# A change to a kernel

A Trainium2 kernel in raw Bass. Each change is traced through the code before it is run; then its result is given, and at the end why.

## The inputs

From the reference program:

~~~python
D_MODEL = 1024
BATCH = 1
SEQ = 1024
DEPTH = 1
N_META = 16
EPS = 1e-6
ATT_HEADS = 8
Q_LORA = 384
KV_LORA = 256
QK_NOPE = 128
QK_ROPE = 64
V_HEAD = 128
ROPE_THETA = 10000.0
ATT_WIDTH = ATT_HEADS * V_HEAD
Q_BLOCK = 128
SSM_HEADS = 16
SSM_HEAD_DIM = 64
SSM_WIDTH = SSM_HEADS * SSM_HEAD_DIM
SSM_GROUPS = 2
SSM_HEADS_PER_GROUP = SSM_HEADS // SSM_GROUPS
SSM_STATE = 128
CONV_K = 4
CHUNK = 128
CONV_DIM = SSM_WIDTH + 2 * SSM_GROUPS * SSM_STATE
MIX_WIDTH = ATT_WIDTH + SSM_WIDTH
D_FF = 4 * D_MODEL
IN_SPLITS = (Q_LORA, KV_LORA, QK_ROPE, SSM_WIDTH, CONV_DIM, SSM_HEADS)
IN_WIDTH = sum(IN_SPLITS)
IN_OFFSETS = tuple(int(v) for v in np.cumsum(IN_SPLITS)[:-1])
kernel_name = "hymba_mla_ssd_sandwich_layer"
_drawn_inputs = setup_inputs
def setup_inputs(seed: int = 0) -> dict:
    key = jax.random.key(seed)
    ks = jax.random.split(key, 24)
    f32 = jnp.float32
    def nrm(k, shape, fan_in):
        return jax.random.normal(k, shape, f32) * (fan_in ** -0.5)
    def gain(k, shape):
        return 1.0 + 0.05 * jax.random.normal(k, shape, f32)
    dt0 = jnp.exp(jax.random.uniform(ks[10], (DEPTH, SSM_HEADS), f32) * (jnp.log(0.1) - jnp.log(0.001)) + jnp.log(0.001))
    return {
        "x": jax.random.normal(ks[0], (BATCH, SEQ, D_MODEL), f32),
        "meta_tokens": jax.random.normal(ks[1], (N_META, D_MODEL), f32),
        "norm_mix_pre": gain(ks[2], (DEPTH, D_MODEL)),
        "w_in": nrm(ks[3], (DEPTH, D_MODEL, IN_WIDTH), D_MODEL),
        "q_a_norm": gain(ks[4], (DEPTH, Q_LORA)),
        "w_q_up": nrm(ks[5], (DEPTH, Q_LORA, ATT_HEADS * (QK_NOPE + QK_ROPE)), Q_LORA),
        "kv_a_norm": gain(ks[6], (DEPTH, KV_LORA)),
        "w_kv_up": nrm(ks[7], (DEPTH, KV_LORA, ATT_HEADS * (QK_NOPE + V_HEAD)), KV_LORA),
        "conv_w": nrm(ks[8], (DEPTH, CONV_K, CONV_DIM), CONV_K),
        "conv_b": 0.01 * jax.random.normal(ks[9], (DEPTH, CONV_DIM), f32),
        "dt_bias": dt0 + jnp.log(-jnp.expm1(-dt0)),
        "a_log": jnp.log(jax.random.uniform(ks[11], (DEPTH, SSM_HEADS), f32, 1.0, 16.0)),
        "d_skip": gain(ks[12], (DEPTH, SSM_HEADS)),
        "ssm_norm": gain(ks[13], (DEPTH, SSM_WIDTH)),
        "w_out": nrm(ks[14], (DEPTH, MIX_WIDTH, D_MODEL), MIX_WIDTH),
        "norm_mix_post": gain(ks[15], (DEPTH, D_MODEL)),
        "norm_mlp_pre": gain(ks[16], (DEPTH, D_MODEL)),
        "w_mlp_up": nrm(ks[17], (DEPTH, D_MODEL, D_FF), D_MODEL),
        "w_mlp_down": nrm(ks[18], (DEPTH, D_FF, D_MODEL), D_FF),
        "norm_mlp_post": gain(ks[19], (DEPTH, D_MODEL)),
    }
def setup_inputs(seed=0):
    import zlib
    import numpy as np
    out = dict(_drawn_inputs(seed))
    spreads = {}
    factors = {'q_a_norm': 8.0, 'kv_a_norm': 8.0, 'conv_b': 39.329, 'd_skip': 8.0, 'ssm_norm': 8.0}
    for name, (base, spread) in spreads.items():
        noise = np.random.default_rng([zlib.crc32(name.encode()), seed]).standard_normal(out[name].shape)
        drawn = base * np.exp(spread * noise) if base else spread * noise
        out[name] = __import__('jax').numpy.asarray(drawn.astype(out[name].dtype))
    for name, factor in factors.items():
        out[name] = (out[name] * factor).astype(out[name].dtype)
    return out
~~~

## The kernel

This version passes the check below. Parts that the changes do not touch are left out, as marked.

~~~python
import numpy as np
import concourse.bass as bass
from concourse import mybir
F32 = mybir.dt.float32
F32R = mybir.dt.float32r
BF16 = mybir.dt.bfloat16
ALU = mybir.AluOpType
ACT = mybir.ActivationFunctionType
AX = mybir.AxisListType
P = 128
D = 1024
SEQ = 1024
# ... lines 13 to 29 left out
class Sems:
# ... lines 31 to 40 left out
    def share(self, first, second):
        for n in first:
            self(n)
        for a, b in zip(first, second):
# ... lines 45 to 66 left out
F_TILES = ("A11", "A12", "A21", "A22", "S1", "S2", "S3", "S4")
F_KEPT = ("A11", "A12", "A22", "S1", "S2", "S3", "S4")
# ... lines 69 to 73 left out
    k.nc, k.io, k.sem, m = nc, io, Sems(nc), Map(nc)
# ... lines 75 to 127 left out
    hi, lo = k.whi[:, slot, 0:width], k.wlo[:, slot, 0:width]
# ... lines 129 to 153 left out
        a, hi, lo = (x[:, :, :].rearrange("p a b -> p (a b)") for x in (src, *dst))
# ... lines 155 to 159 left out
    a, hi, lo = (x[:, :, :, :].rearrange("p a u b -> p (a u b)") for x in (k.wv_f, *k.wv))
# ... lines 161 to 165 left out
    nc, sem, m, ps, io = k.nc, k.sem, k.map, k.ps, k.io
# ... lines 167 to 431 left out
x_tstep x_tlo x_thi x_sum x_raw x_q0 x_q1 x_dlo x_plo x_kept x_hi v_up v_sq v_relu v_landed3 v_landed2 v_landed1 v_landed0 v_hi
# ... lines 433 to 454 left out
    nc, sem, m, ps, io, hT = k.nc, k.sem, k.map, k.ps, k.io, k.hT
# ... lines 456 to 550 left out
            eng.wait_ge(sem("cq_done"), NT)
        elif c == 4:
            eng.wait_ge(sem("ck_done"), NT + 1)
# ... lines 554 to 707 left out
            mm.then_inc(sem("cq_done"), 1)
# ... lines 709 to 722 left out
            mm.then_inc(sem("ck_done"), 1)
# ... lines 724 to 760 left out
                pe.wait_ge(sem("ck_scaled"), NT + 1)
# ... lines 762 to 982 left out
            dve.wait_ge(sem("cq_done"), t + 1)
# ... lines 984 to 994 left out
            dve.wait_ge(sem("ck_done"), t + 1)
# ... lines 996 to 1059 left out
                              ALU.mult).then_inc(sem("ck_scaled"), 1)
# ... lines 1061 to 1201 left out
    hi, lo = (x[:, q % 2, :, :].rearrange("p a b -> p (a b)") for x in k.wl)
    dve.tensor_tensor(lo, k.ps[:, bank, :], hi.bitcast(F32), ALU.subtract).then_inc(k.sem("s_wlo"), 1)
def phase_attend(k):
    nc, sem, m, ps, io = k.nc, k.sem, k.map, k.ps, k.io
# ... lines 1206 to 1252 left out
    def turn_bank(b, i, more=True):
        return (OUT if more else LATE_TURN) if b == NT - 1 and i == NB - 1 else TURN + i % 2
# ... lines 1255 to 1273 left out
    def on_sync(sp):
# ... lines 1275 to 1296 left out
        def pieces(h, first, last):
            for p in list(range(AT[h], AT[h + 1]))[first:last]:
# ... lines 1299 to 1459 left out
    def on_tensor(pe):
        def piece(h, u, n, first=False):
            if n < 2:
                pe.wait_ge(sem("a_cut"), 4 * h + 2 + 2 * n)
            bank = FIRST_BANKS[n] if first else piece_bank(n)
            pbank = ps[:, bank, :]
            if first and bank in FIRST_FREE:
                pe.wait_ge(sem(FIRST_FREE[bank][0]), FIRST_FREE[bank][1])
            if not first and n == 2:
                pe.wait_ge(sem("a_o_lo"), 2 * h)
            elif not first:
# ... lines 1471 to 1498 left out
        def scores(h, u, b, first=False):
            n, s0 = width(b), start(b)
            if b == 0:
                pe.wait_ge(sem("qr_first"), 64) if first else pe.wait_ge(sem("a_qr_in"), 64 * h + 64)
# ... lines 1503 to 1506 left out
            if b >= 2 or not first:
# ... lines 1508 to 1525 left out
        def turn(h, b, more=True):
            pe.wait_ge(sem("a_p"), NT * h + b + 1)
            for i, (_, p0, np_) in of_block(b):
                bank = turn_bank(b, i, more)
# ... lines 1530 to 1571 left out
        def late(h, i, u, more):
            for b in range(3, NT):
                scores(h, u, b)
                if not more and b < 6:
# ... lines 1576 to 1578 left out
                if more and b in (5, 6):
# ... lines 1580 to 1582 left out
                if b == NT - 1 and not more:
# ... lines 1584 to 1632 left out
    def on_scalar(act):
        def high(h, b, more=True):
            for i, (_, p0, np_) in of_block(b):
                act.wait_ge(sem("a_t"), NB * h + i + 1)
                act.activation(pT[0][:, p0:p0 + np_, P * (b % 4):P * (b % 4) + P],
                               ps[:, turn_bank(b, i, more), 0:P * np_].rearrange("p (a b) -> p a b", b=P), ACT.Copy).then_inc(sem("a_t_hi"), 1)
# ... lines 1639 to 1655 left out
        def late(h, i, u, more):
            for b in range(3, NT):
                for n in V_AT.get(b, ())[:1] if u == 0 else ():
                    values(i, n)
                first = b == 6 or (b == 5 and more)
                if first:
                    exp(h, b)
                    if more:
# ... lines 1664 to 1667 left out
                if not first:
# ... lines 1669 to 1671 left out
                if not more:
# ... lines 1673 to 1719 left out
    def on_vector(dve):
# ... lines 1721 to 1735 left out
        def low(h, b, more=True):
            for i, (_, p0, np_) in of_block(b):
                dve.wait_ge(sem("a_t_hi"), NB * h + i + 1)
                hi, lo = (x[:, p0:p0 + np_, P * (b % 4):P * (b % 4) + P] for x in pT)
                dve.tensor_tensor(lo, ps[:, turn_bank(b, i, more), 0:P * np_].rearrange("p (a b) -> p a b", b=P), hi.bitcast(F32),
# ... lines 1741 to 1774 left out
        def late(h, i, u, more):
            for b in range(3, NT):
                if b == NT - 1 and more:
                    normalise(h, b - 1)
                most(h, b)
                if b == NT - 1 and not more:
# ... lines 1781 to 1783 left out
                if b == 6 and not more:
# ... lines 1785 to 1787 left out
                if more and b in (5, 6):
# ... lines 1789 to 1794 left out
                if not more and b != 6:
# ... lines 1796 to 1846 left out
STEPS = 14
SLOTS = 8
def phase_rest(k):
    nc, sem, m, ps, io = k.nc, k.sem, k.map, k.ps, k.io
# ... lines 1851 to 1872 left out
    O_MATS = ({"A12": slot(12), "S2": slot(13), "S3": slot(14), "S4": slot(15), "A11": O_STAGE, "A22": O_STAGE + 4096, "S1": k.o_relu},
              {"A11": o_mats1, "A12": o_mats1 + 4096, "S1": o_mats1 + 8192, "S2": o_mats1 + 12288, "S3": o_mats1 + 16384,
               "S4": O_FB + 6144, "A22": O_FB + 10240})
    mats = [{q: pair(f"w{q}_{u}", [P, 4, P], x)[0] for q, x in O_MATS[u].items()} for u in range(2)]
    sums = [{q: plain(f"r{q}_{u}", [P, 4, P], x + 2048) for q, x in O_MATS[u].items()} for u in range(2)]
    QUARTERS = {"A11": (0, 0), "A12": (0, 1), "A21": (1, 0), "A22": (1, 1)}
    landing = {q: plain(f"land{q}", [P, 4, P], o_landing + 2048 * i) for i, q in enumerate(QUARTERS)}
    first_in = {q: sums[0]["S3" if q == "A21" else q] for q in QUARTERS}
# ... lines 1881 to 1935 left out
    h, o = m.at("m_h", [P, 2, D], F32, o_acc + 320)
    hn, o = m.at("m_hn", [P, 2, D], F32, o)
    assert o == o_early
    early, o = m.at("early", [P, 4, 2, 512], F32R, o_early)
    EARLY = 4
    dt, acum, nacum, dend, cdec = k.dt, k.acum, k.nacum, k.dend, k.cdec
    ss, v, s_, r, t_, bias = k.st
    rg = cdec[:, 0, :]
    W = (k.whi, k.wlo)
    PASSES = ((0, 0), (0, 1), (1, 0))
    heads, by_head = by_heads, per_head
    half = lambda a, g: a[:, 512 * g:512 * g + 512]
    rows = rows_of
    MIXES = [(t, c) for t in range(LAST - 1) for c in range(2)] + [(LAST - 1, 0), (LAST, 0), (LAST - 1, 1), (LAST, 1)]
    nth_mix = {x: i for i, x in enumerate(MIXES)}
    mix_half = {(t, c): 1 - c if (t, c) in ((LAST, 0), (LAST - 1, 1)) else c for t, c in MIXES}
    nth_half = {x: sum(mix_half[y] == mix_half[x] for y in MIXES[:i]) for i, x in enumerate(MIXES)}
    UNITS = [(0, 0), (1, 0), (0, 1), (1, 1)] + [(t, c) for t in range(2, NT - 2) for c in range(2)] + [(NT - 2, 0), (NT - 1, 0), (NT - 2, 1), (NT - 1, 1)]
    unit = {u: i for i, u in enumerate(UNITS)}
    FIRST_MM = {(0, 0): (0, 1), (1, 0): (6, 7), (0, 1): (5, 2), (1, 1): (4, 3)}
    def unit_banks(i):
        return FIRST_MM[UNITS[i]] if i < 4 else ((6, 7), (0, 1))[i % 2]
    FUSED = (0, 1, NT - 2, NT - 1)
    TURN_BANKS = ((2, 3), (4, 5))
    SEG, SIM, MIX = (7, 5), 6, 4
    STATS = [(1, 0), (1, 1), (2, 0), (2, 1)] + [(q, t) for t in range(2, NT - 2) for q in (1, 2)] + [(1, NT - 2), (2, NT - 2), (1, NT - 1), (2, NT - 1)]
    stat = {x: i for i, x in enumerate(STATS)}
    up = io["w_mlp_up"][0].rearrange("(k p) (g n) -> g k p n", p=P, n=GRP)
    down = io["w_mlp_down"][0].rearrange("(g j p) (c n) -> g j c p n", p=P, j=FT, n=512)
    up_q = io["w_mlp_up"][0].rearrange("(i k p) (g e n) -> g e i p k n", i=2, p=P, e=2, n=P)
    down_q = io["w_mlp_down"][0].rearrange("(g j p) (c n) -> g j c p n", j=2, p=P, n=512)
    quarter = lambda x, i, h: x[:, 4 * i:4 * i + 4, 512 * h:512 * h + 512]
    B11, B21, B22 = ([quarter(x, i, h) for x in HM] for i, h in ((0, 0), (1, 0), (1, 1)))
    FIRST = [(0, 0), (1, 0), (2, 0), (3, 0), (2, 1), (3, 1), (0, 1), (1, 1)]
    FIRST_BANK = (6, 7, 0, 1, 2, 3, 4, 5)
    def first_tile(n):
        j, h = FIRST[n]
        return (fb if j // 2 else fa)[:, 2 * h + j % 2, :]
    PRODUCTS = ("A11", "S1", "S2", "S4", "S3", "A12", "A22")
    MOVING = {"A11": B11, "S1": T1, "S2": T2, "S4": B22, "S3": T3, "A12": B21, "A22": T4}
    X, Y, Z, V = 0, 1, 2, 3
    BANK_OF = {"A11": X, "S1": Y, "S2": X, "S4": Y, "S3": X, "A12": Z, "A22": X}
    RESULTS = (("A21", Y, 2), ("A22", V, 1), ("A11", Z, 0), ("A12", X, None))
    FLOW = [(0, "A11"), (0, "A12"), (1, "A11"), (1, "A12")] + [(0, q) for q in ("S1", "S2", "S4", "S3", "A22")]
    FLOW += [(1, q) for q in ("S1", "S2", "S4", "S3")] + [(2, "A11"), (1, "A22")] + [(2, q) for q in PRODUCTS[1:]]
    FLOW += [(i, q) for i in range(3, STEPS) for q in PRODUCTS]
    at_product = {x: UP + n + 1 for n, x in enumerate(FLOW)}
    def sub_end(i):
# ... lines 1984 to 1994 stand in the diff
        return fa[:, F_TILES.index(q), :]
    def sub_bank(i, which):
        return ps[:, 4 * (i % 2) + which, :]
    DOWN = (("A11", "B11"), ("A12", "B21"), ("S2", "T2"), ("S1", "T1"), ("S3", "T3"), ("S4", "B22"), ("A22", "T4"))
    ALL = len(DOWN) * PAIRS
    TOP, LOW = 0, 4
    SUMMED = (2, 4, 5, 6)
    def nth_sum(q):
        return PAIRS * SUMMED.index(q // PAIRS) + q % PAIRS + 1
    def nth_w(q):
        return sum(x // PAIRS != 3 for x in range(q % SLOTS, q + 1, SLOTS))
    def two(x):
        return x.rearrange("p (c n) -> p c n", c=2)
    def whole_row(a, t):
        return a[:, t, :, :].rearrange("p c n -> p (c n)")
    def on_sync(sp):
        def load_xh(t):
            for i in range(2):
                sp.dma_start(xh[t % 2][i][:, :].bitcast(F32), rows(k.d_xh[i], t)).then_inc(sem(f"s_xh_in{t % 2}"), 16)
        def load_xw(t):
            for i in range(2):
                sp.dma_start(xwh[i][:, :].bitcast(F32), rows(k.d_xw[i], t)).then_inc(sem("s_xw_in"), 16)
        def load_skip(t):
            sp.dma_start(y[:, t % 2, :].rearrange("p (k n) -> p k n", n=P), k.d_xT[t]).then_inc(sem(f"s_xD_in{t % 2}"), 16)
        def load_z(t):
            sp.dma_start(zs[:, :].rearrange("p (k n) -> p k n", n=P), k.d_zT[t]).then_inc(sem("s_z_in"), 16)
        def load_bT(t):
            for i in range(2):
                sp.dma_start(bT[i][:, :, :].bitcast(F32), k.d_bt[i][t]).then_inc(sem("s_bT_in"), 16)
        def load_cT(t):
            for i in range(2):
                sp.dma_start(cT[i][:, :, :].bitcast(F32), k.d_ct[i][t]).then_inc(sem("s_cT_in"), 16)
        def load_bt(t):
            for i in range(2):
                sp.dma_start(bt[i][:, :].bitcast(F32), rows(k.d_b[i], t)).then_inc(sem("s_bt_in"), 16)
        def load_tile(src, t):
            for i in range(2):
                sp.dma_start(aT[i][:, (t + 1) % 2, :, :].bitcast(F32), src[i][t]).then_inc(sem(f"s_at_in{t % 2}"), 16)
        def load_ssm(t):
            for a, src in zip(parts_of(t), k.d_ssm):
                sp.dma_start(a.bitcast(F32), src[t]).then_inc(sem(ssm_in(t)[0]), 16)
        def store_mix(t, c):
            sp.wait_ge(sem("s_mixc"), nth_mix[t, c] + 1)
            sp.dma_start(half(rows(k.d_mix, t), c), half(mixs, mix_half[t, c])).then_inc(sem(f"s_mix_sent{mix_half[t, c]}"), 16)
        def store_ssm(t):
            sp.wait_ge(sem("s_glo"), 2 * t + 2)
            for i in range(2):
                sp.dma_start(k.d_ssm[i][t], gT[i][:, :, :].bitcast(F32)).then_inc(sem("s_sent"), 16)
# ... lines 2043 to 2126 left out
        def load_quarter(i, q):
            e, half_k = QUARTERS[q]
            sp.dma_start(unsplit(i, q)[:, :, :], up_q[FIRST_SUB + i, e, half_k]).then_inc(sem("x_q1" if i else "x_q0"), 16)
        next_tile(3)
        next_tile(4)
        for t in range(NT):
# ... lines 2133 to 2136 left out
            if t == LAST:
                sp.wait_ge(sem("v_cut"), HALF - EARLY)
                load_quarter(0, "A11")
                load_quarter(0, "A22")
                sp.wait_ge(sem("m_mm"), len(UNITS))
                load_quarter(0, "A21")
                load_quarter(0, "A12")
            store_h(t)
            if t >= 2:
                next_tile(t + 3)
            if t + 2 < NT:
                if t >= 2:
                    load_mix(t + 2)
                sp.wait_ge(sem("m_hn"), t + 1)
                sp.wait_ge(sem(f"m_sent{t % 2}"), 16 * (t // 2 + 1))
                load_h(t + 2)
            if t == 0:
                up_blocks(0, STAGES)
            if t == NT - 4:
                up_blocks(STAGES, 2 * STAGES)
        def store_tile(g, q, src):
            sp.dma_start(k.d_f[F_KEPT.index(q), g], src).then_inc(sem("f_sent1" if g == 1 else "f_sent"), 16)
        def store_first(n0, n1):
            for n in range(n0, n1):
                j, h = FIRST[n]
                if (j % 2, h) != (0, 1):
                    sp.wait_ge(sem("v_sq"), n + 1)
                    store_tile(j // 2, {(0, 0): "A11", (1, 0): "A12", (1, 1): "A22"}[j % 2, h], first_tile(n))
        def store_sums(g, done):
            for u, q in enumerate(("S1", "S2", "S3", "S4")):
                sp.wait_ge(sem("f_sum"), done + u + 1)
                store_tile(g, q, (fa if g != 1 else fb)[:, F_TILES.index(q), :])
        def down_f(q):
            p, g = q // PAIRS, q % PAIRS
            sp.dma_start(F_RAW[q % SLOTS][:, :], k.d_f[F_KEPT.index(DOWN[p][0]), g]).then_inc(sem(f"f_in{q % SLOTS}"), 16)
        def down_w(q):
            p, g = q // PAIRS, q % PAIRS
            if p == 3:
                return
            j, c = {"B11": (0, 0), "B21": (1, 0), "T2": (1, 1), "T3": (1, 1), "B22": (1, 1), "T4": (1, 0)}[DOWN[p][1]]
            sp.dma_start(W_RAW[q % SLOTS][:, :], down_q[g, j, c]).then_inc(sem(f"w_in{q % SLOTS}"), 16)
        for u in range(2):
            sp.wait_ge(sem(f"m_sent{u}"), 16 * NT // 2)
        sp.wait_ge(sem("m_hn"), NT)
        for q in ("A21", "A22", "A11", "A12"):
            load_quarter(1, q)
        store_first(0, 6)
        store_sums(1, 0)
        store_first(6, 8)
        store_sums(0, 4)
        for i in range(STEPS):
            g = FIRST_SUB + i
            done = UP + 4 * i
# ... lines 2190 to 2197 stand in the diff
                sp.wait_ge(sem("v_up"), at_product[i, "S2"])
                for q in range(4, 6):
                    down_f(q)
                    down_w(q)
                sp.wait_ge(sem("v_up"), at_product[i, "S3"])
                for q in range(6, SLOTS):
                    down_f(q)
# ... lines 2205 to 2216 stand in the diff
            store_tile(g, "S1", ftile("S1"))
            sp.wait_ge(sem("v_sq"), done + 3)
            store_tile(g, "A11", ftile("A11"))
            for u, q in ((1, "S2"), (2, "S3")):
                sp.wait_ge(sem("f_sum"), done + u + 1)
                store_tile(g, q, ftile(q))
            sp.wait_ge(sem("v_sq"), done + 4)
            store_tile(g, "A12", ftile("A12"))
            sp.wait_ge(sem("f_sum"), done + 4)
            store_tile(g, "S4", ftile("S4"))
        for q in range(SLOTS, ALL):
            sp.wait_ge(sem("d_used"), q - SLOTS + 1)
            if q == PAIRS - 2:
                sp.wait_ge(sem("f_sent"), 16 * len(F_KEPT) * (PAIRS - 1))
            down_f(q)
            down_w(q)
            if q == 3 * PAIRS:
                sp.dma_start(e_wrow[:, :], io["norm_mlp_post"][0].partition_broadcast(P)).then_inc(sem("e_w_in"), 16)
                sp.dma_start(e_h[:, :], rows(io["out"][0], LAST)).then_inc(sem("m_h_in0"), 16)
            g = q - SLOTS
            if g < PAIRS:
                sp.dma_start(t1buf[:, g, :], down_q[g, 0, 0]).then_inc(sem(f"t_in{g // 8}"), 16)
                sp.dma_start(b12buf[:, g, :], down_q[g, 0, 1]).then_inc(sem(f"t_in{g // 8}"), 16)
        for c in (1, 0):
            sp.wait_ge(sem("e_half"), 2 - c)
            sp.dma_start(half(rows(io["out"][0], LAST), c), c_low[:, 3, c, :]).then_inc(sem("m_sent0"), 16)
        sp.wait_ge(sem("e_sent"), 16 * LAST)
        sp.wait_ge(sem("m_sent0"), 16 * NT // 2 + 32)
    def on_gpsimd(pool):
        def gate(t, g):
            part = half(y[:, t % 2, :], g)
            pool.wait_ge(sem("s_y1"), 4 * t + 2 * g + 2)
            pool.wait_ge(sem("s_t1"), t + 1)
            pool.tensor_tensor(part, part, half(t1, g), ALU.add).then_inc(sem("s_ya"), 1)
            pool.wait_ge(sem("s_ya"), 2 * t + g + 1)
            pool.wait_ge(sem("s_z_in"), 16 * t + 16)
            pool.tensor_tensor(part, part, half(zs, g), ALU.mult).then_inc(sem("s_gz"), 1)
        def chunk(t):
            if t < LAST:
                pool.wait_ge(sem("s_stlo"), t + 1)
                pool.tensor_tensor(heads(state[:, :]), heads(state[:, :]), by_head(cdec[:, t, :]), ALU.mult).then_inc(sem("s_dec"), 1)
            if t:
                gate(t - 1, 1)
            else:
                pool.wait_ge(sem("a_o"), 2 * HEADS)
                for n in range(RING - STAGES, RING):
                    cut_block(pool, k, "u", n, 512, at=WO_ORDER[n])
            gate(t, 0)
            if t == 1:
                for q in range(SH // 4):
                    pool.tensor_tensor(run[1][:, 4 * q:4 * q + 4, :], k.turned[:, 1, :].bitcast(F32).unsqueeze(1).broadcast_to([P, 4, P]),
                                       k.heads[:, 4 * q:4 * q + 4].unsqueeze(2).broadcast_to([P, 4, P]), ALU.mult).then_inc(sem("s_run1"), 1)
        for t in range(NT):
            chunk(t)
        gate(LAST, 1)
        def residual(t):
            pool.wait_ge(sem("m_scaled"), t - 1)
            pool.wait_ge(sem(f"m_h_in{t % 2}"), 16 * (t // 2 + 1))
            pool.tensor_tensor(h[:, t % 2, :], mix[:, t % 2, :], h[:, t % 2, :], ALU.add).then_inc(sem("m_h"), 1)
        def early_cut(n):
            pool.wait_ge(sem(f"v_landed{n % STAGES}"), 16)
            src, hi, lo = k.stage[:, n, :], early[:, n, 0, :], early[:, n, 1, :]
            pool.tensor_tensor(hi, src, k.zero[:, 0:1].broadcast_to([P, 512]), ALU.add).then_inc(sem("e_step"), 1)
            pool.wait_ge(sem("e_step"), n + 1)
            pool.tensor_tensor(lo, src, hi.bitcast(F32), ALU.subtract).then_inc(sem("e_cut"), 1)
        for t in range(2, NT - 2):
            early_cut(t - 2)
            residual(t)
        def weight_sums(i):
            own = sem("x_raw")
            if i:
                pool.wait_ge(sem("x_q1"), 64 * i)
            else:
                pool.wait_ge(sem("x_q0"), 64)
                pool.wait_ge(sem("m_weighted"), len(FUSED))
            if i == 1:
                pool.wait_ge(sem("v_up"), UP)
            if i >= 2:
                pool.wait_ge(sem("v_up"), sub_end(i - 2))
            s1, s2, s3, s4 = (sums[i % 2][q][:, :, :] for q in ("S1", "S2", "S3", "S4"))
            a11, a12, a21, a22 = (unsplit(i, q)[:, :, :] for q in ("A11", "A12", "A21", "A22"))
            pool.tensor_tensor(s1, a21, a22, ALU.add).then_inc(own, 1)
            pool.wait_ge(own, 4 * i + 1)
            pool.tensor_tensor(s2, s1, a11, ALU.subtract).then_inc(own, 1)
            pool.tensor_tensor(s3, a11, a21, ALU.subtract).then_inc(own, 1)
            pool.wait_ge(own, 4 * i + 2)
# ... lines 2303 to 2313 stand in the diff
            pool.wait_ge(sem("v_sq"), count)
            pool.tensor_tensor(at("S1"), at("A21"), at("A22"), ALU.add).then_inc(own, 1)
            pool.wait_ge(own, base + 1)
            pool.tensor_tensor(at("S2"), at("S1"), at("A11"), ALU.subtract).then_inc(own, 1)
            pool.tensor_tensor(at("S3"), at("A11"), at("A21"), ALU.subtract).then_inc(own, 1)
# ... lines 2319 to 2330 stand in the diff
                pool.wait_ge(sem("m_weighted"), len(FUSED))
                pool.wait_ge(sem("m_hn"), NT)
                for n in HEAD_USE[:-1]:
# ... lines 2334 to 2340 stand in the diff
            for g in range(PAIRS // 2 * u, PAIRS // 2 * u + PAIRS // 2):
                pool.tensor_tensor(t1buf[:, g, :], b12buf[:, g, :], t1buf[:, g, :], ALU.subtract).then_inc(sem("d_t1"), 1)
        for p in SUMMED:
            for g in range(PAIRS):
                q = PAIRS * p + g
                w = W_RAW[q % SLOTS][:, :]
                pool.wait_ge(sem(f"w_in{q % SLOTS}"), 16 * nth_w(q))
                if p == 2:
                    pool.wait_ge(sem("d_t1"), g + 1)
                    pool.tensor_tensor(w, w, t1buf[:, g, :], ALU.subtract).then_inc(sem("d_sum"), 1)
                elif p == 4:
                    pool.tensor_tensor(w, w, b12buf[:, g, :], ALU.subtract).then_inc(sem("d_sum"), 1)
                elif p == 5:
                    pool.wait_ge(sem("d_wlo"), 4 * PAIRS)
                    pool.tensor_tensor(t1buf[:, g, :], t1buf[:, g, :], w, ALU.subtract).then_inc(sem("d_sum"), 1)
                else:
                    pool.wait_ge(sem("d_sum"), nth_sum(q - PAIRS))
                    pool.tensor_tensor(w, w, t1buf[:, g, :], ALU.add).then_inc(sem("d_sum"), 1)
        for u in range(2):
            pool.wait_ge(sem(f"m_sent{u}"), 16 * NT // 2)
        for t in range(LAST):
            pool.wait_ge(sem("e_scaled"), t + 1)
            pool.dma_start(rows(io["out"][0], t), whole_row(c_top if t < 4 else c_low, t % 4), accum_op=ALU.add).then_inc(sem("e_sent"), 16)
    def on_tensor(pe):
        def similar(t):
            pe.wait_ge(sem("s_bT_in"), 32 * t + 32)
            pe.wait_ge(sem("s_cT_in"), 32 * t + 32)
            pe.wait_ge(sem("s_wm"), 4 * t)
            if t >= 2:
                squares(t - 2, SIM, 2 * P)
            similar_products(pe, k, SIM)
        def squares(t, bank, at):
            pe.wait_ge(sem("s_sqr"), 2 * t + 2)
            pe.wait_ge(sem("s_one"), 1)
            for g in range(GROUPS):
                mm = pe.matmul(ps[:, bank, at + 2 * g:at + 2 * g + 2], sqs[:, t % 2, g, :], one[:, :], start=True, stop=True)
            mm.then_inc(sem("s_ssq"), 1)
        def decays(t, q):
            bank = SEG[q % 2]
            if 4 * t + q >= 2:
                pe.wait_ge(sem("s_masked"), 4 * t + q - 1)
            if t == 4 and q == 0:
                pe.wait_ge(sem("s_run1"), SH // 4)
            decay_products(pe, k, t, q, bank)
        def along(t):
            pe.wait_ge(sem("s_st"), t + 1)
            along_products(pe, k, t)
        def carried(t):
            pe.wait_ge(sem("s_E"), t + 1)
# ... lines 2390 to 2536 left out
        def product(i, q):
            n = PRODUCTS.index(q)
            bank = sub_bank(i, BANK_OF[q])
            low, made = low_made(i, q)
            pe.wait_ge(sem(low), made)
            if i < 2 and q in ("A11", "S1", "A12"):
                pe.wait_ge(sem("v_sq"), {"A11": (3, 7), "S1": (4, 8), "A12": (5, 7)}[q][i])
            elif q == "A11":
                pe.wait_ge(sem("v_sq"), UP + 4 * (i - 1))
            if i == 0 and q in ("S1", "S2", "S3", "A22"):
                pe.wait_ge(sem("x_tlo"), 2 * ("S1", "S2", "S3", "A22").index(q) + 2)
            if q in ("S2", "S4", "S3"):
                pe.wait_ge(sem("x_kept"), 3 * i + n - 1)
            if q == "A22":
                pe.wait_ge(sem("x_sum"), 3 * i + 2)
            fresh, last = q in ("A11", "S1", "A12"), q in ("S4", "A12", "A22")
            for kk in range(4):
                for a, b in PASSES:
                    mm = pe.matmul(bank, mats[i % 2][q][a][:, kk, :], MOVING[q][b][:, kk, :],
# ... lines 2556 to 2567 left out
        def down_products():
            pe.wait_ge(sem("fresh"), 2)
            for p in range(len(DOWN)):
                if p == 0:
                    pe.wait_ge(sem("v_sq"), UP + 4 * (STEPS - 1))
                elif p == 1:
                    pe.wait_ge(sem("v_sq"), UP + 4 * STEPS)
# ... lines 2575 to 2618 left out
    def on_scalar(act):
# ... lines 2620 to 2737 left out
            for n in range(n0, n1):
                act.wait_ge(sem(f"v_landed{n % STAGES}"), 16 * (n // STAGES + 1))
                act.activation(k.whi[:, n - EARLY, :], k.stage[:, n % STAGES, :], ACT.Copy).then_inc(sem("v_hi"), 1)
        def first_relu(n):
            act.wait_ge(sem("v_up"), n + 1)
            act.activation(first_tile(n), ps[:, FIRST_BANK[n], :], ACT.Relu).then_inc(sem("v_relu"), 1)
        square(1, 0)
        root(1, 0)
        square(1, 1)
        square(2, 0)
        root(1, 1)
        root(2, 0)
        scaled(0)
        square(2, 1)
        root(2, 1)
        scaled(1)
        for t in range(2, NT - 2):
            square(1, t)
            root(1, t)
            high_tile(t - 2)
            square(2, t)
            root(2, t)
            scaled(t)
        high_tile(NT - 4)
        act.wait_ge(sem("m_mm"), unit[NT - 1, 0] + 1)
        up_cuts(EARLY, HALF)
        square(1, NT - 2)
        root(1, NT - 2)
        high_tile(NT - 3)
        square(2, NT - 2)
        root(2, NT - 2)
        scaled(NT - 2)
        square(1, NT - 1)
        root(1, NT - 1)
        square(2, NT - 1)
        root(2, NT - 1)
        scaled(NT - 1)
        def table_high(n, c):
            x, src = TABLES[n]
            act.wait_ge(sem("x_tstep"), 8 + c - 1 if n == 0 else 16)
            if n == 2:
                act.wait_ge(sem("x_tlo"), 2 + c + 1)
            if n == 3:
                act.wait_ge(sem("x_tlo"), c + 1)
            act.activation(x[0][:, 2 * c:2 * c + 2, :], src[:, 2 * c:2 * c + 2, :], ACT.Copy).then_inc(sem("x_thi"), 1)
        def weights_high(i, *names):
            for q in names:
                if i == 1 and q in ("A11", "A12"):
# ... lines 2786 to 2792 stand in the diff
        def kept(i, n):
            act.wait_ge(sem("v_up"), at_product[i, PRODUCTS[n]])
            act.activation(kept_at[:, n, :], sub_bank(i, BANK_OF[PRODUCTS[n]]), ACT.Copy).then_inc(sem("x_kept"), 1)
        def relu(i, n):
            q, bank, with_kept = RESULTS[n]
            if n == 0:
                act.wait_ge(sem("f_sent"), 16 * len(F_KEPT) * (FIRST_SUB + i - 1))
            if with_kept is None:
                act.wait_ge(sem("v_up"), sub_end(i))
            else:
                act.wait_ge(sem("x_sum"), 3 * i + n + 1)
            act.activation(ftile(q), sub_bank(i, bank), ACT.Relu).then_inc(sem("v_relu"), 1)
        def down_high(q):
            s, p, g = q % SLOTS, q // PAIRS, q % PAIRS
            act.wait_ge(sem(f"f_in{s}"), 16 * (q // SLOTS + 1))
            act.activation(F_AT[s][0][:, :], F_RAW[s][:, :], ACT.Copy).then_inc(sem("d_fhi"), 1)
            if p == 3:
                src = t1buf[:, g, :]
            else:
                src = W_RAW[s][:, :]
                if p in SUMMED and p != 5:
                    act.wait_ge(sem("d_sum"), nth_sum(q))
                else:
                    act.wait_ge(sem(f"w_in{s}"), 16 * nth_w(q))
            act.activation(W_AT[s][0][:, :], src, ACT.Copy).then_inc(sem("d_whi"), 1)
        weights_high(0, "A22", "S1", "A11")
        first_relu(0)
        first_relu(1)
        high_tile(NT - 2)
        weights_high(0, "S2", "S3", "A12", "S4")
        first_relu(2)
        high_tile(NT - 1)
        weights_high(1, "A11", "A12")
        for n in range(3, 7):
            first_relu(n)
        act.wait_ge(sem("m_mm"), len(UNITS) + 1)
        for c in range(2):
            table_high(0, c)
        first_relu(7)
        for n in range(1, 4):
            for c in range(2):
                table_high(n, c)
            if n == 1:
                act.wait_ge(sem("f_sent1"), 16 * len(F_KEPT))
            kept(0, n - 1)
        for i in range(STEPS):
            more = i + 1 < STEPS
            if i:
                kept(i, 0)
            if more:
                weights_high(i + 1, *(("A22",) if i == 0 else ("A22", "S1", "A11")))
            if i:
                kept(i, 1)
            if i == 0:
                weights_high(1, "S1", "S2", "S3", "S4")
            elif more:
                weights_high(i + 1, "S2", "S3")
            if i:
                kept(i, 2)
            if more and i:
                weights_high(i + 1, "A12", "S4")
            for n in range(3):
                relu(i, n)
            if not more:
# ... lines 2857 to 2897 left out
    def on_vector(dve):
# ... lines 2899 to 3023 left out
                dve.tensor_tensor(k.wlo[:, n - EARLY, :], k.stage[:, n % STAGES, :], k.whi[:, n - EARLY, :].bitcast(F32), ALU.subtract).then_inc(sem("v_cut"), 1)
        def first_square(n):
            dve.wait_ge(sem("v_relu"), n + 1)
            dve.tensor_tensor(first_tile(n), ps[:, FIRST_BANK[n], :], first_tile(n), ALU.mult).then_inc(sem("v_sq"), 1)
        def whole(i, h, c):
            return [x[:, 4 * i + 2 * c:4 * i + 2 * c + 2, 512 * h:512 * h + 512].bitcast(F32) for x in HM]
        TABLE_STEPS = ((QC, (0, 0), None, ALU.add), (QA, (1, 1), None, ALU.add), (QB, (0, 1), None, ALU.add), (QD, QB, QC, ALU.subtract),
                       (QB, QA, QB, ALU.subtract), (QA, QB, QC, ALU.add), (QC, (1, 0), None, ALU.add), (QC, QC, QA, ALU.subtract))
        def table_step(n):
            dst, a, b, op = TABLE_STEPS[n]
            for c in range(2):
                part = slice(2 * c, 2 * c + 2)
                if n:
                    dve.wait_ge(sem("x_tstep"), 2 * n + c - 1)
                x, y = whole(*a, c) if b is None else (a[:, part, :], b[:, part, :])
                dve.tensor_tensor(dst[:, part, :], x, y, op).then_inc(sem("x_tstep"), 1)
        def table_low(n, c):
            x, src = TABLES[n]
            part = slice(2 * c, 2 * c + 2)
            dve.wait_ge(sem("x_thi"), 2 * n + c + 1)
            dve.tensor_tensor(x[1][:, part, :], src[:, part, :], x[0][:, part, :].bitcast(F32), ALU.subtract).then_inc(sem("x_tlo"), 1)
        def weight_low(i, q):
            dve.wait_ge(sem("x_hi"), 7 * i + highs(i).index(q) + 1)
            hi, lo = mats[i % 2][q]
            dve.tensor_tensor(lo[:, :, :], unsplit(i, q)[:, :, :], hi[:, :, :].bitcast(F32), ALU.subtract).then_inc(sem("x_dlo"), 1)
        def total(i, n):
            q, bank, with_kept = RESULTS[n]
            dve.wait_ge(sem("x_kept"), 3 * i + with_kept + 1)
            dve.wait_ge(sem("v_up"), at_product[i, ("S4", "S3", "A12")[n]])
            dve.tensor_tensor(sub_bank(i, bank), sub_bank(i, X if bank == V else bank), kept_at[:, with_kept, :], ALU.add).then_inc(sem("x_sum"), 1)
        def squared(i, n):
            q, bank, with_kept = RESULTS[n]
            dve.wait_ge(sem("v_relu"), UP + 4 * i + n + 1)
            dve.tensor_tensor(ftile(q), sub_bank(i, bank), ftile(q), ALU.mult).then_inc(sem("v_sq"), 1)
        def summed_tile(i, n):
            dst, a, b, op, need = (("S1", "A21", "A22", ALU.add, 2), ("S2", "S1", "A11", ALU.subtract, 3), ("S3", "A11", "A21", ALU.subtract, 3),
                                   ("S4", "A12", "S2", ALU.subtract, 4))[n]
            dve.wait_ge(sem("v_sq"), UP + 4 * i + need)
            if dst in ("S2", "S4"):
                dve.wait_ge(sem("f_sum"), UP + 4 * i + (1 if dst == "S2" else 2))
            dve.tensor_tensor(ftile(dst), ftile(a), ftile(b), op).then_inc(sem("f_sum"), 1)
        def down_low(q):
            s, p, g = q % SLOTS, q // PAIRS, q % PAIRS
            dve.wait_ge(sem("d_fhi"), q + 1)
            dve.tensor_tensor(F_AT[s][1][:, :], F_RAW[s][:, :], F_AT[s][0][:, :].bitcast(F32), ALU.subtract).then_inc(sem("d_flo"), 1)
            dve.wait_ge(sem("d_whi"), q + 1)
            if p == 5:
                dve.wait_ge(sem("d_sum"), nth_sum(q))
            src = t1buf[:, g, :] if p == 3 else W_RAW[s][:, :]
# ... lines 3073 to 3083 stand in the diff
            total(i, 2)
            squared(i, 2)
            summed_tile(i, 1)
            summed_tile(i, 2)
            if not more:
                dve.wait_ge(sem("fresh"), 2)
                down_low(0)
                down_low(1)
            squared(i, 3)
            summed_tile(i, 3)
        def weighted(t):
            dve.wait_ge(sem("m_add"), unit[t, 1] + 1)
            if t == 0:
                dve.wait_ge(sem("m_w_in"), 16)
            if t >= 2:
                dve.wait_ge(sem("m_turned"), 2 * t - 2)
            dve.tensor_tensor(hn[:, t % 2, :], mix[:, t % 2, :], wrow[:, :], ALU.mult).then_inc(sem("m_weighted"), 1)
        def fused(t):
            i = stat[1, t]
            dve.wait_ge(sem("m_weighted"), FUSED.index(t) + 1)
            dve.wait_ge(sem("m_rs"), 5 * i + 5)
            dve.wait_ge(sem(f"m_h_in{t % 2}"), 16 * (t // 2 + 1))
            if t:
                dve.wait_ge(sem("m_h"), t)
            dve.scalar_tensor_tensor(h[:, t % 2, :], hn[:, t % 2, :], r[:, i:i + 1], h[:, t % 2, :], ALU.mult, ALU.add).then_inc(sem("m_h"), 1)
        add(0)
        add(1)
        add(2)
        add(3)
        weighted(0)
        stats(1, 0)
        fused(0)
        weighted(1)
        stats(1, 1)
        stats(2, 0)
        fused(1)
        add(4)
        stats(2, 1)
        for t in range(2, NT - 2):
            add(unit[t, 1])
            stats(1, t)
            scale(t)
            low_tile(t - 2)
            add(unit[t + 1, 0])
            stats(2, t)
        add(unit[NT - 1, 0])
        low_tile(NT - 4)
        up_cuts(EARLY, HALF)
        add(unit[NT - 2, 1])
        weighted(NT - 2)
        stats(1, NT - 2)
        fused(NT - 2)
        low_tile(NT - 3)
        stats(2, NT - 2)
        add(unit[NT - 1, 1])
        weighted(NT - 1)
        stats(1, NT - 1)
        fused(NT - 1)
        dve.wait_ge(sem("m_mm"), len(UNITS))
        table_step(0)
        stats(2, NT - 1)
        first_square(0)
        first_square(1)
        low_tile(NT - 2)
        first_square(2)
        low_tile(NT - 1)
        dve.wait_ge(sem("m_lo"), 2 * NT)
# ... lines 3151 to 3163 stand in the diff
        table_step(7)
        for c in range(2):
            table_low(0, c)
        first_square(7)
        for n in range(1, 4):
            for c in range(2):
                table_low(n, c)
        for i in range(STEPS):
            up_sub(i)
        def added(p, bank, dst, kept_by):
            dve.wait_ge(sem("d_used"), PAIRS * (p + 1))
            dve.wait_ge(sem("d_keep"), kept_by)
            for t in range(4):
                dve.tensor_tensor(dst(t), ps[:, bank + t, :], dst(t), ALU.add).then_inc(sem("d_add"), 1)
        for q in range(ALL):
            if q == 2 * PAIRS + SLOTS + 1:
                added(1, LOW, lambda t: c_top[:, t, 0, :], 4)
            if q == 5 * PAIRS + SLOTS + 1:
                added(4, TOP, lambda t: c_low[:, t, 1, :], 12)
            if q == 6 * PAIRS + SLOTS + 1:
                added(5, LOW, lambda t: c_top[:, t, 1, :], 12)
            if q >= 2:
                down_low(q)
        def row_rsqrt(n, own):
            rsqrt_after(dve, k, r[:, own], v[:, own], s_[:, own], t_[:, own], "e_root", n + 1, "e_rs", 5 * n)
        top = slice(0, 4)
        dve.wait_ge(sem("e_sq"), 8)
        dve.wait_ge(sem("e_w_in"), 16)
        rsqrt_before(dve, k, v[:, top], ss[:, top], 1.0 / D, "e_v", 1)
        low_v = v[:, 8:12]
        rsqrt_before(dve, k, low_v, ss[:, 8:12], 1.0 / D, "e_half_v", 1)
        row_rsqrt(0, top)
        for t in range(4):
            row = whole_row(c_top, t)
            dve.scalar_tensor_tensor(row, row, r[:, t:t + 1], e_wrow[:, :], ALU.mult, ALU.mult).then_inc(sem("e_scaled"), 1)
        dve.tensor_tensor(c_low[:, 3, 1, :], c_low[:, 3, 1, :], half(e_wrow, 1), ALU.mult).then_inc(sem("e_last"), 1)
        dve.wait_ge(sem("e_half_v"), 1)
        for t in range(4):
            own = slice(4 + t, 5 + t)
            dve.wait_ge(sem("e_sq"), 8 + t + 1)
            dve.scalar_tensor_tensor(v[:, own], ss[:, own], 1.0 / D, v[:, 8 + t:9 + t], ALU.mult, ALU.add).then_inc(sem("e_v"), 1)
            if t < 3:
                row_rsqrt(t + 1, own)
                dve.scalar_tensor_tensor(c_low[:, t, 0, :], ps[:, TOP + t, :], r[:, own], half(e_wrow, 0), ALU.mult, ALU.mult).then_inc(sem("e_part"), 1)
                dve.scalar_tensor_tensor(c_low[:, t, 1, :], c_low[:, t, 1, :], r[:, own], half(e_wrow, 1), ALU.mult, ALU.mult).then_inc(sem("e_scaled"), 1)
            else:
                dve.tensor_tensor(c_low[:, 3, 0, :], ps[:, TOP + 3, :], half(e_wrow, 0), ALU.mult).then_inc(sem("e_last"), 1)
                row_rsqrt(t + 1, own)
                dve.wait_ge(sem("e_last"), 2)
# ... lines 3213 to 3293 left out
~~~

## The check

Each version is built for the chip and then run in the instruction-level simulator with its race detector on. The run must end, and the outputs must be finite and agree with the reference within bounds. A version can fail by a data race, a semaphore race, a deadlock, NaN or inf, wrong values, a read of memory that it has not written, or a refusal by the build. The simulator fills memory that was never written with NaN and refuses most reads of bytes that still belong to an earlier tile. The race detector takes semaphore waits and drains, with what follows from them, as order. Queue order serves between TensorE's matmuls and transposes, except in the row-tile case below; on another engine it does not order a compute instruction's write after an earlier compute instruction's read, whatever the distance. It also counts as data races, when nothing orders them, two engines on one PSUM bank and 32-partition quadrant, reads included; two matmuls from different row tiles of one tiling mode into one bank and quadrant; and two Pool instructions in which different Q7 cores both read or both write the same 16 partitions, the cores being counted from each operand's start partition. A wait on an engine's compute instruction covers its earlier compute instructions. Most reads of SBUF or PSUM bytes last written under another tensor's name are refused, padding included.

## Change 1, to the kernel above

~~~diff
--- before.py
+++ after.py
@@ -1984,11 +1984,10 @@
         return at_product[i, "A22"]
     def highs(i):
         return ("A11", "A12", "A22", "S1", "S2", "S3", "S4") if i == 1 else ("A22", "S1", "A11", "S2", "S3", "A12", "S4")
-    PLOWS = ("A11", "S1", "S2", "S4")
     def dlows(i):
-        return ("A12", "A22", "S3") if i == 1 else ("A22", "S3", "A12")
+        return highs(i)
     def low_made(i, q):
-        return ("x_plo", 4 * i + PLOWS.index(q) + 1) if q in PLOWS else ("x_dlo", 3 * i + dlows(i).index(q) + 1)
+        return "x_dlo", 7 * i + dlows(i).index(q) + 1
     def unsplit(i, q):
         return sums[i % 2][q] if q[0] == "S" else first_in[q] if i == 0 else landing[q]
     def ftile(q):
@@ -2190,8 +2189,7 @@
             if i == STEPS - 1:
                 sp.wait_ge(sem("fresh"), 2)
                 sp.wait_ge(sem("v_up"), sub_end(i - 1))
-                sp.wait_ge(sem("x_plo"), 4 * STEPS)
-                sp.wait_ge(sem("x_dlo"), 3 * STEPS)
+                sp.wait_ge(sem("x_dlo"), 7 * STEPS)
                 for q in range(4):
                     down_f(q)
                     down_w(q)
@@ -2205,12 +2203,9 @@
                     down_w(q)
             if i + 2 < STEPS:
                 sp.wait_ge(sem("x_raw"), 4 * (i + 1) + 4)
-                sp.wait_ge(sem("x_plo"), 4 * (i + 1) + 1)
-                load_quarter(i + 2, "A21")
-                load_quarter(i + 2, "A11")
-                sp.wait_ge(sem("x_dlo"), 3 * (i + 1) + 3)
-                load_quarter(i + 2, "A22")
-                load_quarter(i + 2, "A12")
+                sp.wait_ge(sem("x_dlo"), max(low_made(i + 1, q)[1] for q in ("A11", "A12", "A22")))
+                for q in ("A21", "A11", "A22", "A12"):
+                    load_quarter(i + 2, q)
             sp.wait_ge(sem("v_sq"), done + 2)
             store_tile(g, "A22", ftile("A22"))
             sp.wait_ge(sem("f_sum"), done + 1)
@@ -2303,11 +2298,6 @@
             if i == 1:
                 pool.wait_ge(sem("f_sent1"), 16 * len(F_KEPT))
             pool.tensor_tensor(s4, a12, s2, ALU.subtract).then_inc(own, 1)
-        def weight_lows(i, names):
-            for q in names:
-                pool.wait_ge(sem("x_hi"), 7 * i + highs(i).index(q) + 1)
-                hi, lo = mats[i % 2][q]
-                pool.tensor_tensor(lo[:, :, :], unsplit(i, q)[:, :, :], hi[:, :, :].bitcast(F32), ALU.subtract).then_inc(sem("x_plo"), 1)
         def first_sums(f, count, base):
             own = sem("f_sum")
             at = lambda q: f[:, F_TILES.index(q), :]
@@ -2319,12 +2309,9 @@
             pool.wait_ge(own, base + 2)
             pool.tensor_tensor(at("S4"), at("A12"), at("S2"), ALU.subtract).then_inc(own, 1)
         weight_sums(0)
-        weight_lows(0, PLOWS)
-        weight_lows(1, PLOWS[:1])
         first_sums(fb, 6, 0)
         first_sums(fa, 8, 4)
         weight_sums(1)
-        weight_lows(1, PLOWS[1:])
         for i in range(2, STEPS):
             if i == 4:
                 pool.wait_ge(sem("m_mm"), len(UNITS))
@@ -2334,7 +2321,6 @@
                     pool.sem_clear(sem(n))
                 pool.sem_clear(sem(HEAD_USE[-1])).then_inc(sem("fresh"), 1)
             weight_sums(i)
-            weight_lows(i, PLOWS)
         pool.wait_ge(sem("fresh"), 2)
         for u in range(2):
             pool.wait_ge(sem(f"t_in{u}"), 16 * PAIRS)
@@ -2786,7 +2772,7 @@
                     act.wait_ge(sem("x_q1"), 64)
                     act.wait_ge(sem("m_turned"), 2 * NT)
                 else:
-                    act.wait_ge(sem("x_raw"), 4 * i + {"A22": 1, "S1": 1, "A11": 1, "S2": 2, "S3": 3, "A12": 4, "S4": 4}[q])
+                    act.wait_ge(sem("x_raw"), 4 * i + {"A22": 1, "S1": 2, "A11": 3, "S2": 4, "S3": 3, "A12": 4, "S4": 4}[q])
                 if i == 1 and q == "A22":
                     act.wait_ge(sem("f_sent1"), 16 * len(F_KEPT))
                 act.activation(mats[i % 2][q][0][:, :, :], unsplit(i, q)[:, :, :], ACT.Copy).then_inc(sem("x_hi"), 1)
@@ -3073,11 +3059,14 @@
             dve.tensor_tensor(W_AT[s][1][:, :], src, W_AT[s][0][:, :].bitcast(F32), ALU.subtract).then_inc(sem("d_wlo"), 1)
         def up_sub(i):
             more = i + 1 < STEPS
-            for q in dlows(i + 1) if more else ():
-                if (i, q) != (0, "A12"):
-                    weight_low(i + 1, q)
+            first = 2 if i == 0 else 0
+            lows = dlows(i + 1)[first:] if more else ()
+            for q in lows[:5]:
+                weight_low(i + 1, q)
             total(i, 0)
             total(i, 1)
+            for q in lows[5:]:
+                weight_low(i + 1, q)
             squared(i, 0)
             squared(i, 1)
             summed_tile(i, 0)
@@ -3151,13 +3140,14 @@
         table_step(1)
         first_square(3)
         table_step(2)
-        for q in ("A22", "S3", "A12"):
+        for q in dlows(0):
             weight_low(0, q)
         table_step(3)
         first_square(4)
         table_step(4)
         table_step(5)
         first_square(5)
+        weight_low(1, "A11")
         weight_low(1, "A12")
         table_step(6)
         first_square(6)
~~~

### Trace

1. Hunks in order.
   - `dlows` returns `highs(i)`. `low_made` always gives `"x_dlo", 7*i + index + 1`, and `PLOWS` goes.
   - SP at `i == STEPS - 1` waits `x_dlo >= 98` in place of the `x_plo` and `x_dlo` pair.
   - SP landing reloads wait one maximum of `x_dlo`, then issue four loads.
   - Pool loses `weight_lows` with its three calls and the loop call, and so its `x_hi` waits.
   - ACT `x_raw` offsets become S1 2, A11 3, S2 4.
   - DVE `up_sub` makes seven lows (five for i=0), split around `total`.
   - The DVE prologue makes all seven lows of unit 0, then `weight_low(1, "A11")` before `"A12"`.

2. Index against issue order. The prologue issues `dlows(0)` = A22,S1,A11,S2,S3,A12,S4, giving `x_dlo` 1..7. Then (1,A11)=8 and (1,A12)=9, which match `highs(1)` indices 0 and 1. `up_sub(0)` has `first = 2`, so A22,S1,S2,S3,S4 give 10..14; `lows[:5]` takes all and `lows[5:]` is empty. `up_sub(1)` gives 15..19, then A12=20 and S4=21. `up_sub(12)` ends at 98 and `up_sub(13)` makes none. PE waits (0,A11)>=3, (0,A12)>=6, (1,A11)>=8, (2,A11)>=17. Every wait names its own increment, and only DVE increments `x_dlo`.

3. In-place bytes. `sums[u][q]` is placed at `x + 2048` with size 4*128*4 = 2048 B, beside the `pair` at x. `pair` itself is left out, so its lo half being at x+2048 is the natural reading. The raw S tile, and at i=0 the raw A11, A12 and A22 too, would then be the bytes that `lo` overwrites. Can DVE overwrite a raw tile that Pool still has to read?
   - A22 is read by s1 (increment 1); ACT waits 1.
   - S1 is read by s2 (2); ACT waits 2.
   - A11 is read by s2 and s3 (3); ACT waits 3.
   - S2 is read by s4 (4); ACT waits 4.
   - A12 is read by s4; ACT waits 4. S3 and S4 have no other reader.
   DVE waits `x_hi` for that very high part, so each low follows Pool's last read. The three raised offsets are exactly the ones the move from Pool requires.

4. Unit 1. A11 and A12 skip `x_raw`, but their raws are in `landing`, while their lows go to `o_mats1 + 2048` and, for A12, `o_mats1 + 6144`. Those bytes are guarded through `x_hi` by ACT's `m_turned >= 2*NT`, and the landed data by `x_q1 >= 64`. For A22, in fb's bytes, ACT waits `f_sent1`; `weight_low(1, "A22")` waits `x_hi >= 10`, which follows it. S4's raw write by Pool keeps its own `f_sent1` wait. These close.

5. Reuse by parity. The lows of unit i+1 write mats read by PE for unit i-1. The first high waits `x_raw >= 4(i+1)+1`, produced by Pool after `v_up >= sub_end(i-1)`. For i=1 this is `sub_end(0)`, and FLOW puts all seven products of unit 0 at or before (0,A22). FLOW likewise puts (1,A22) after all other products of unit 1. Conversely, Pool writing S1 of unit 2 over DVE's old low is ordered by PE: each product waited for its `x_dlo`, and S4 covers 7. ACT's reads are covered since each low waited `x_hi`. This closes in both directions.

6. Landing reload. At i=0 SP waits `x_raw >= 8` and `x_dlo >= max(8, 9, 10) = 10`. At i=1 it waits 12 and max(17,20,15)=20. A21 is read only by Pool s1 and s3, covered by `x_raw`. A11, A12 and A22 are read by ACT, then by DVE, both covered. Could the later reload corrupt the counting on `x_q1`? The reload for unit i+2 follows `x_raw = 4(i+1)+4`, hence Pool's wait of 64(i+1). ACT's wait of 64 is covered by `x_dlo >= 10`, through `x_hi`. No wait can be met by other increments.

7. Deadlock in the prologue. DVE's `weight_low(0,"S4")` needs `x_hi >= 7`. Before it DVE ran `first_square(3)`, needing `first_relu(3)`, which ACT issues after all seven highs of unit 0 and both (1,A11), (1,A12). So `x_hi` is 9 already, and the two lows of unit 1 are free as well. ACT's first three highs now wait `x_raw >= 3`; Pool's `weight_sums(0)` needs only `x_q0` and `m_weighted`, which DVE produces earlier, and s4 at i=0 has no `f_sent1` wait. `table_high(0)` needs `x_tstep` 7 and 8, from `table_step(3)`, before `first_square(7)`. No cycle.

8. Deadlock in `up_sub(0)`. DVE now needs `x_hi >= 14` before `total(0,0)`. ACT issues those after `kept(0,0..2)`, the last needing (0,S2), which PE can run with `x_dlo` 9 and the table lows made before `up_sub(0)`. Pool's `weight_sums(1)` needs `v_up >= UP`, `x_q1 >= 64`, `f_sent1` and its first sums; SP issues those stores before its loop. Nothing there needs `total(0,0)` or (0,A22).

9. Middle trip, i=1. PE's order is ...(1,S3),(2,A11),(1,A22). (2,A11) needs `x_dlo` 17, the third low of `up_sub(1)`. It needs `x_hi` 17, so ACT's `kept(1,0)` ((1,A11) done) and `x_raw` 11, so Pool past `sub_end(0)` with `x_q1 >= 128`. Those loads came at SP i=0 after `x_dlo` 10. The fifth low needs `x_hi` 19, after `kept(1,1)`, i.e. (1,S1) done. `total(1,0)` needs `x_kept` 6 and (1,S4); `total(1,1)` needs (1,S3). A12 and S4 then need `x_hi` 21, which ACT issues right after `kept(1,2)`. (1,A22) needs `x_sum` 5, already made. SP's wait of 20 is met without the unit 3 loads. The same pattern repeats for later i, where (i+1,A11) follows (i,A22).

10. Last trip. At i=13 SP waits `fresh`, `sub_end(12)` and `x_dlo >= 98`. `up_sub(12)` reaches 98 with its last low, after `total(12,1)`, which needs only (12,S3). The landing reads by Pool, ACT and DVE all precede 98 through `x_raw` and `x_hi`, so the visible reuse is ordered.

11. Lost Pool waits. Did the clears at i=4 or `first_sums` lean on the old `x_hi` waits? Before i=4 Pool has waited `sub_end(1)` in `weight_sums(3)`. PE there waited `x_dlo` 14, which follows `x_hi` 14 and ACT's `m_turned` and `f_sent1` waits. `x_q1 >= 192` covers SP's earlier waits. `first_sums(fb, 6, 0)` waits `v_sq >= 6`, so it follows ACT's relus and their earlier highs. `HEAD_USE` is defined in left-out lines; the printed chain covers all engines' head work.

12. Legality and leftovers. The new DVE subtract has the same SBUF operands, tensor names and exact in-place shape as the removed Pool one, and DVE already did it for A22 and S3. The name `x_plo` remains in a printed list without use, and its printed waits are all gone. Whether a left-out line waits on it is not shown.

13. Weighing. No fault is met on the printed lines. The riskiest new access is DVE's low part overwriting raw S1, S2 or unit 0's A11 while Pool still sums. It is closed by `{"A22": 1, "S1": 2, "A11": 3, "S2": 4, ...}` followed by DVE's `x_hi` wait. The forecast is a pass.

Verdict before the run: it passes the check (chance of passing: 92 in 100).

### Result

The version passed the check. It also gave the right result on a Trainium2 chip.

## Why change 1 passed

A near version failed with a data race:

~~~text
RaceCondition: Single-core race (core 0)
WRITE(wS1_1lo_203) without proper synchronization with prior op READ(rS1_1_221) which is Pool instruction #494, but this WRITE is only synchronized with Pool instructions through #493.
Prior Instruction I-3225 :  PL TensorTensor wait:S[ck_done]>=5 out=[dt.float32@rS2_1_222_set:[[512, 128], [1, 512]]] in=[dt.float32@rS1_1_221_set:[[512, 128], [1, 512]], dt.float32@landA11_226_set:[[512, 128], [1, 512]]] op=AluOpType.subtract  update:S[ck_done]++1
[cut]
~~~

From that version to this one:

~~~diff
--- before.py
+++ after.py
@@ -2773,5 +2773,5 @@
                     act.wait_ge(sem("m_turned"), 2 * NT)
                 else:
-                    act.wait_ge(sem("x_raw"), 4 * i + {"A22": 1, "S1": 1, "A11": 1, "S2": 2, "S3": 3, "A12": 4, "S4": 4}[q])
+                    act.wait_ge(sem("x_raw"), 4 * i + {"A22": 1, "S1": 2, "A11": 3, "S2": 4, "S3": 3, "A12": 4, "S4": 4}[q])
                 if i == 1 and q == "A22":
                     act.wait_ge(sem("f_sent1"), 16 * len(F_KEPT))
~~~

The easiest place to break was in-place reuse when the S1, S2 and A11 lows moved from Pool to DVE. The message shows that `wS1_1lo` overlays raw `rS1_1`, which Pool still reads when it forms `s2 = s1 - a11`.

Pool's increments in `weight_sums` are s1=1, s2=2, s3=3 and s4=4. ACT now waits for `"S1": 2, "A11": 3, "S2": 4`, the last Pool reader of each tile. DVE's low waits on `x_hi` for that high part, so Pool's read, ACT's read and DVE's write form a chain.

In the near version S1 waited only for offset 1. That covers the write of S1, not its read by s2. The message matches exactly: Pool #494 reads `rS1_1` and `landA11` into `rS2_1` after a wait of `>=5`, which is 4*1+1, so this is unit 1. The DVE write was synchronized only through #493. The semaphore prints as `ck_done`, likely through `share`.

The passing kernel had the same offset 1, but Pool wrote the S1 low itself, after its own `pool.wait_ge(own, 4 * i + 2)` before s4. That wait is still in `weight_sums`, but it orders Pool's own later instructions and what waits for them, and in the near version the S1 low of unit 1 is neither.

The deciding rule comes from the checker and the message: a compute instruction's write on one engine needs to be ordered after an earlier compute instruction's read of the same bytes on another, by semaphore waits or drains with what follows from them. The like case for S2, whose raw tile s4 reads, is not run. A11 is overwritten in place only in unit 0, and there DVE's lows already follow `first_square(3)`, whose relu ACT issues after its waits for `x_raw` 4.

The trace in hindsight. The forecast was right. Step 3 decided it, matching each raised offset to Pool's last reader; the near run's message confirms that reasoning for S1.

Step 3 goes too far in "exactly the ones the move from Pool requires": A11's raw tile is in place only in unit 0, for later units it is in `landing`, and in unit 0 DVE's wait in `first_square(3)` already covers Pool's four sums, so on the printed lines its raised offset is not needed.

Step 10 is false in "which needs only (12,S3)": `total(12, 1)` also waits `x_kept` >= 3*12+1+1 = 38, and the last low waits `x_hi` >= 98. Both are reachable, so the order claimed there stands.

Step 3 rested on a guess about the left-out `pair`; the message settles the overlap for S1 in slot 1. Step 12 left open whether an unprinted line waits on `x_plo`; the pass shows that no such wait blocks the run. The deadlock walks of steps 7 to 9 are borne out by the completed run.

To carry over. When an in-place write moves to another engine, find the last reader of the overwritten bytes and check that the semaphore value waited for covers that read, not merely the write that produced the data.
